# Four-block trunk: RWKV mixer, FFN, gated attention, mixture of experts

A Trainium2 kernel in Tile, and a series of changes to it. Each change is traced through the code, then its result is given.

The kernel keeps the 256 tokens' residual in two SBUF tiles `res[0]` and `res[1]` and runs RWKV, FFN, attention and expert stages over it, each adding its output to `res`. Weights stream from HBM through rotating `raw` tiles and are split into high and low `F32R` parts, so that TensorE can form near-fp32 products in PSUM. All PSUM tiles share one tag `ps` with eight slots of one bank each, and the scheduler derives waits from tile accesses and slot releases. The expert stage gathers tokens by one-hot matmuls and runs eight experts unrolled; if `top`, the largest slot position, is 128 or more, an `Else` arm runs a further `For_i` loop over the experts. `finish` then computes the final RMS statistics, scales `res` by them and by the gains that `last_gains()` spreads over PSUM, and sends the result to `out`.

## The inputs

The reference program's inputs, by name, type and shape:

~~~text
x: float32 [1, 256, 1024]
norm_g: float32 [2, 2, 1024]
final_g: float32 [1024]
rwkv_mu: float32 [1, 6, 1024]
rwkv_w_rkv: float32 [1, 3, 1024, 1024]
rwkv_w0: float32 [1, 1024]
rwkv_w1: float32 [1, 1024, 64]
rwkv_w2: float32 [1, 64, 1024]
rwkv_a0: float32 [1, 1024]
rwkv_a1: float32 [1, 1024, 64]
rwkv_a2: float32 [1, 64, 1024]
rwkv_g1: float32 [1, 1024, 128]
rwkv_g2: float32 [1, 128, 1024]
rwkv_k_k: float32 [1, 1024]
rwkv_k_a: float32 [1, 1024]
rwkv_r_k: float32 [1, 16, 64]
rwkv_gn_g: float32 [1, 1024]
rwkv_gn_b: float32 [1, 1024]
rwkv_w_o: float32 [1, 1024, 1024]
fox_w_in: float32 [1, 1024, 4112]
fox_b_f: float32 [1, 16]
fox_q_gain: float32 [1, 64]
fox_k_gain: float32 [1, 64]
fox_w_o: float32 [1, 1024, 1024]
ffn_w_gu: float32 [1, 1024, 7168]
ffn_w_down: float32 [1, 3584, 1024]
moe_w_router: float32 [1, 1024, 8]
moe_w_gu: float32 [1, 8, 1024, 7168]
moe_w_down: float32 [1, 8, 3584, 1024]
~~~

## The kernel

This version passes the check below. Parts that the changes do not touch are left out, as marked.

~~~python
import math
from contextlib import ExitStack
import numpy as np
import concourse.bass as bass
import concourse.tile as tile
from concourse import mybir
from concourse._compat import with_exitstack
F32 = mybir.dt.float32
F32R = mybir.dt.float32r
I32 = mybir.dt.int32
AF = mybir.ActivationFunctionType
ALU = mybir.AluOpType
AX = mybir.AxisListType
PSUM = bass.MemoryType.PSUM
DRAM = bass.MemoryType.DRAM
D = 1024
T = 256
H = 16
HD = 64
F = 3584
E = 8
KB = D // 128
FB = F // 128
NU = 45
OPT = dict(
# ... lines 26 to 45 left out
NRA = 3
NRB = 4
NWH = 4
NWL = 3
N_EARLY = 62
AHEAD = 200
GN_EPS = 64e-5
RMS_EPS = 1e-6
DECAY_C = math.exp(-0.5)
_C = {}
# ... lines 56 to 60 left out
CW = _off
C_RWKV = (0, _C["odd16"][1])
C_FOX = (_C["tri_full"][0], _C["amask"][1])
C_MOE = (_C["tri_strict"][0], CW)
# ... lines 65 to 69 left out
    def put(n, a):
        c[:, _C[n][0]:_C[n][1]] = a
# ... lines 72 to 88 left out
def bcast_rows(ap1d, n, off, parts=128):
    return bass.AP(tensor=ap1d.tensor, offset=ap1d.offset + off, ap=[[0, parts], [1, n]])
@with_exitstack
def tile_trunk(ctx: ExitStack, tc: tile.TileContext, x, norm_g, final_g, mu, w_rkv, w0, w1, w2, a0, a1, a2,
# ... lines 93 to 95 left out
    cpool = ctx.enter_context(tc.tile_pool(name="cpool", bufs=1))
    spool = ctx.enter_context(tc.tile_pool(name="spool", bufs=2))
    psum = ctx.enter_context(tc.tile_pool(name="psum", bufs=8, space=PSUM))
    dpool = ctx.enter_context(tc.tile_pool(name="dpool", bufs=1, space=DRAM))
    def ps(name="ps"):
        return psum.tile([128, 512], F32, name=name, tag="ps")
    res = [cpool.tile([128, D], F32, name=f"res{t}") for t in range(2)]
    nc.sync.dma_start(res[0], x[0, 0:128, :])
    ctile = {}
    def load_consts(pool, rng):
        t = pool.tile([128, rng[1] - rng[0]], F32, name=f"C{rng[0]}")
        nc.scalar.dma_start(t, cst[:, rng[0]:rng[1]])
        ctile[rng] = t
    def cc(n, lo=0, hi=None, parts=slice(0, 128)):
        a, b = _C[n]
        for rng, t in ctile.items():
            if rng[0] <= a and b <= rng[1]:
                return t[parts, a - rng[0] + lo:(b if hi is None else a + hi) - rng[0]]
        raise KeyError(n)
# ... lines 115 to 117 left out
    epsr = cpool.tile([128, 1], F32, name="epsr")
    nc.gpsimd.memset(epsr, GN_EPS)
    epsq = cpool.tile([128, 1], F32, name="epsq")
    nc.gpsimd.memset(epsq, RMS_EPS)
    NV = 12
    vstack = ExitStack()
    vstack.enter_context(tc.using_default_side("right"))
    vrow = vstack.enter_context(tc.tile_pool(name="vrowp", bufs=1)).tile([NV, D], F32, name="vrow")
# ... lines 126 to 129 left out
    vt = cpool.tile([128, KB, NV], F32, name="vt")
# ... lines 131 to 135 left out
    def vcol(row, k):
        return vt[:, k, row:row + 1]
    kpn = lambda w: w.rearrange("(k p) n -> p k n", p=128)
    class Weights:
        def __init__(self, free, sp, specs, la):
            self.free, self.sp, self.specs, self.la = list(free), sp, specs, la
            self.once = None
            self.raw, self.out = [], []
            self.nd = self.nsp = self.ng = 0
        def load(self):
            while self.free and self.nd < len(self.specs):
                src, (a, w) = self.specs[self.nd]
                pool = self.free.pop(0)
                t = pool.tile([128, a, w], F32, name="raw", tag="raw")
# ... lines 150 to 152 left out
        def more(self, pool, n, once=False):
            if once:
                self.once = pool
            self.free += [pool] * n
            self.load()
        def split_ahead(self):
            self.load()
            while self.nsp < min(self.ng + self.la, len(self.specs)):
                self.split_next()
        def split_next(self):
            t, pool = self.raw.pop(0)
            hl = [sp.tile(list(t.shape), F32R, name=nm, tag=nm) for sp, nm in zip(self.sp, ("wh", "wl"))]
            split(t, *hl)
            self.out.append(hl)
            self.nsp += 1
            if pool is not self.once:
                self.free.append(pool)
            self.load()
        def get(self):
            self.load()
            while self.nsp < min(self.ng + 1 + self.la, len(self.specs)):
                self.split_next()
            self.ng += 1
            return self.out.pop(0)
    def split(src, hi, lo):
        nc.scalar.copy(hi, src)
        nc.vector.tensor_tensor(lo, src, hi.bitcast(F32), ALU.subtract)
    def mm3(o, lh, ll, rh, rl, first, last):
        nc.tensor.matmul(o, lh, rh, start=first, stop=False)
        nc.tensor.matmul(o, lh, rl, start=False, stop=False)
        nc.tensor.matmul(o, ll, rh, start=False, stop=last)
    def mm3s(o, wh, wl, xh, xl, first, last):
        nc.tensor.matmul(o, wh, xh, start=first, stop=False)
        nc.tensor.matmul(o, wh, xl, start=False, stop=False)
        nc.tensor.matmul(o, wl, xh, start=False, stop=last)
    def rms_stats(t):
        ss = spool.tile([128, 2], F32, name="ss", tag="ss", bufs=4)
        for i in range(2):
            nc.scalar.activation(ps("junk"), res[t][:, i * 512:(i + 1) * 512], AF.Square, accum_out=ss[:, i:i + 1])
        rs = spool.tile([128, 1], F32, name="rs", tag="rs", bufs=4)
        nc.vector.tensor_scalar(rs, ss[:, 1:2], 1.0 / D, RMS_EPS, ALU.mult, ALU.add)
        nc.scalar.activation(rs, ss[:, 0:1], AF.Sqrt, bias=rs, scale=1.0 / D)
        nc.vector.reciprocal(rs, rs)
        return rs
    def rms_T(uT, grow, t):
        n = KB // len(uT)
        rs = rms_stats(t)
        for hf in range(2):
            xn = spool.tile([128, 512], F32, name="xn", tag="xn")
            nc.scalar.activation(xn, res[t][:, hf * 512:(hf + 1) * 512], AF.Copy, scale=rs)
            p = ps("ptr")
            for j in range(4):
                nc.tensor.transpose(p[:, j * 128:(j + 1) * 128], xn[:, j * 128:(j + 1) * 128], ident)
            for i in range(4 // n):
                k = hf * 4 + i * n
                nc.vector.tensor_tensor(
                    uT[k // n][:, :, t * 128:(t + 1) * 128],
                    p[:, i * n * 128:(i + 1) * n * 128].rearrange("p (j t) -> p j t", t=128),
                    vt[:, k:k + n, grow:grow + 1].to_broadcast([128, n, 128]), ALU.mult)
    class Norm:
        def __init__(self, grow, u32, uh=None, ul=None):
            self.grow, self.u32, self.uh, self.ul = grow, u32, uh, ul
            self.rs, self.ss, self.late = [None] * 2, {}, []
        def stat(self, t, hf):
            if hf == 0 and t not in self.ss:
                self.ss[t] = spool.tile([128, 2], F32, name="ss", tag="ss", bufs=4)
            junk = ps("junk") if self.grow is not None else spool.tile([128, 512], F32, name="junk", tag="xn")
            nc.scalar.activation(junk, res[t][:, hf * 512:(hf + 1) * 512], AF.Square, accum_out=self.ss[t][:, hf:hf + 1])
        def scale(self, t):
            if self.rs[t] is None:
                self.rs[t] = spool.tile([128, 1], F32, name="rs", tag="rs", bufs=4)
            rs, ss = self.rs[t], self.ss[t]
            nc.vector.tensor_scalar(rs, ss[:, 1:2], 1.0 / D, RMS_EPS, ALU.mult, ALU.add)
            nc.scalar.activation(rs, ss[:, 0:1], AF.Sqrt, bias=rs, scale=1.0 / D)
            nc.vector.reciprocal(rs, rs)
        def rows(self, t, hf):
            ts = slice(t * 128, (t + 1) * 128)
            p = ps("ptr")
            for j in range(4):
                k = hf * 4 + j
                nc.tensor.transpose(p[:, j * 128:(j + 1) * 128], res[t][:, k * 128:(k + 1) * 128], ident)
            u = self.u32[hf][:, :, ts]
            nc.vector.tensor_tensor(u, p.rearrange("p (j t) -> p j t", t=128),
                                    vt[:, hf * 4:hf * 4 + 4, self.grow:self.grow + 1].to_broadcast([128, 4, 128]),
                                    ALU.mult)
            if self.uh is not None:
                split(u, self.uh[hf][:, :, ts], self.ul[hf][:, :, ts])
        def added(self, t, hf):
            self.flush()
            self.late.append((t, hf))
        def flush(self):
            for t, hf in self.late:
                with tc.high_priority(offset=AHEAD):
                    self.rows(t, hf)
                    self.stat(t, hf)
                    if hf == 1:
                        self.scale(t)
            self.late = []
        def all(self):
            for t in range(2):
                for hf in range(2):
                    self.added(t, hf)
            self.flush()
        def across(self, pool):
            p = ps("prs")
            for t in range(2):
                nc.tensor.matmul(p[:, t * 128:(t + 1) * 128], self.rs[t].to_broadcast([128, 128]), ident,
                                 start=True, stop=True)
            rsb = pool.tile([128, T], F32, name="rsb")
            nc.vector.tensor_copy(rsb, p[:, 0:T])
            return rsb
    def norm_tiles(pool):
        return [[pool.tile([128, 4, T], F32 if n == "u32" else F32R, name=f"{n}{i}", tag=f"{n}{i}") for i in range(2)]
                for n in ("u32", "uh", "ul")]
    def add_res(t, nh, p):
        cs = slice(nh * 512, (nh + 1) * 512)
        with tc.high_priority(offset=AHEAD):
            nc.vector.tensor_tensor(res[t][:, cs], res[t][:, cs], p, ALU.add)
    def out_proj_part(pw, W, k0, a, lhs, norm=None):
        ws = [W.get() for _ in range(2)]
        for t in range(2):
            for nh in range(2):
# ... lines 275 to 277 left out
                if k0 + a == KB:
                    add_res(t, nh, pw[t][nh])
                    norm.added(t, nh)
    def sq_specs(w, a, n0=0, nhs=2):
        return [(kpn(w)[:, i * a:(i + 1) * a, n0 + nh * 512:n0 + (nh + 1) * 512], (a, 512))
                for nh in range(nhs) for i in range(KB // a)]
    def op_specs(w, a):
        return [(kpn(w)[:, i * a:(i + 1) * a, nh * 512:(nh + 1) * 512], (a, 512))
                for i in range(KB // a) for nh in range(2)]
    dn_view = lambda w: w.rearrange("(c k p) n -> c p k n", p=128, k=2)
    def ffn_specs():
        sp = []
        for c in range(7):
            for gu in range(2):
                for kh in range(2):
                    n0 = gu * F + c * 512
                    sp.append((kpn(ff_gu[0])[:, kh * 4:kh * 4 + 4, n0:n0 + 512], (4, 512)))
        return sp + [(dn_view(ff_dn[0])[c], (2, D)) for c in range(14)]
# ... lines 296 to 303 left out
    CH = [(0, 1024), (1024, 1024), (2048, 1024), (3072, 512)]
# ... lines 305 to 313 left out
    def rwkv():
        es = ExitStack()
        qpool = es.enter_context(tc.tile_pool(name="rq", bufs=8))
        xpool = es.enter_context(tc.tile_pool(name="rx", bufs=2))
        mpool = es.enter_context(tc.tile_pool(name="rm", bufs=2))
        wsp = es.enter_context(tc.tile_pool(name="rws", bufs=OPT["sb"]))
        upool = es.enter_context(tc.tile_pool(name="ru", bufs=OPT["nu"]))
        lpool = es.enter_context(tc.tile_pool(name="rl", bufs=2))
        wraw = es.enter_context(tc.tile_pool(name="rwr", bufs=4))
        U2 = lambda shape, name, dt=F32: upool.tile(shape, dt, name=name, tag="u")
# ... lines 324 to 330 left out
        def mark(*key):
            done[key] = now[0]
        def free(n, kind):
            stock[kind].extend([now[0]] * n)
        def last(n, *key):
            calls[key] = calls.get(key, 0) + 1
            return calls[key] == n
# ... lines 338 to 408 left out
        hw = lpool.tile([65, T], F32, name="hw", bufs=1)
        ha = lpool.tile([65, T], F32, name="ha", bufs=1)
        hg = lpool.tile([128, T], F32, name="hg", bufs=1)
        nc.gpsimd.memset(hw[64:65, :], 1.0)
        nc.gpsimd.memset(ha[64:65, :], 1.0)
        def lora_w(parts, name):
            w = qpool.tile([128, KB, 128], F32, name=name, tag="Q")
            wm = qpool.tile([128, KB, 128], F32, name=name + "m", tag="Q")
# ... lines 417 to 464 left out
        def mixed(key, n):
# ... lines 466 to 470 left out
            for i in range(4):
                yield "W", ("d", i)
                if i % pair == 0:
                    yield "Q" if key == "k" else "U", 1 if whole else 2
                    tiles = [pool.tile([128, 2 * pair, T], F32 if whole else F32R, name=f"x{key}{nm}",
# ... lines 476 to 502 left out
        def wload(i):
            raw[i] = wraw.tile([128, 2, 512], F32, name="raw", tag="raw")
            nc.sync.dma_start(raw[i], specs[i][0])
        def loads():
            for i in range(len(specs)):
                if i >= 4:
                    yield "W", ("rawfree", i - 4)
                yield "D", (1.46,), "i"
                wload(i)
                mark("raw", i)
        def weights():
            ns = []
            for i, key in enumerate(wkey):
# ... lines 516 to 525 left out
                hi, lo = (wsp.tile([128, 2, 512], F32R, name=nm, tag=nm) for nm in ("wh", "wl"))
# ... lines 527 to 532 left out
        def mm(o, x, w, first, last):
            if w[1] is None:
                nc.tensor.matmul(o, x[0], w[0], start=first, stop=last)
            else:
                mm3(o, x[0], x[1], w[0], w[1], first, last)
# ... lines 538 to 580 left out
        def bonus(nh, t):
            yield "W", ("v", nh), ("bsum", nh, t)
            yield "G", cost_g(512)
            v = vsb[nh, t]
            nc.gpsimd.tensor_tensor(h3(v), h3(v), bsum[nh, t][:, :, None].to_broadcast([128, 8, HD]), ALU.mult)
            mark("bonus", nh, t)
        def bc_tile(src, nh, name):
            b = U2([128, 512], name)
            nc.scalar.dma_start(b, bcast_rows(src, 512, nh * 512))
            return b
        nhc = {}
        def decay_w(nh):
# ... lines 593 to 605 left out
            PC[nh] = lpool.tile([64, 8, 4], F32, name="PC", tag="PC")
            Mab[nh] = mpool.tile([64, 4, 8, 64], F32, name="Mab")
            nhc[nh] = w2s, a2s, kkb, kab, rkb
            mark("dw", nh)
        def operands(nh, t):
# ... lines 611 to 647 left out
            rn = lpool.tile([128, 8], F32, name="rn")
# ... lines 649 to 681 left out
            for par in range(2):
                Q[nh, t, par] = qpool.tile([128, 4, 2, 128], F32, name="Q", tag="Q")
# ... lines 684 to 696 left out
            bsum[nh, t] = lpool.tile([128, 8], F32, name="bs", tag=f"bs{nh}{t}", bufs=1)
# ... lines 698 to 712 left out
        BKT = {}
# ... lines 714 to 753 left out
        def solve(nh):
# ... lines 755 to 758 left out
            dU, dW = (dpool.tile([2, 32, 32, 32], F32, name=f"{n}{nh}") for n in ("dU", "dW"))
# ... lines 760 to 764 left out
            U = xpool.tile([128, 32, 32], F32, name="U", tag="x4")
            W = U2([128, 16, 32], "W")
# ... lines 767 to 774 left out
            for s in range(1, 31):
                n, w = (s + 1) // 2, 31 - s
                yield "V", 0.25 + 2 * n * w / 960
                tm = lpool.tile([128, 128], F32, name="tm", tag="tm", bufs=2)
# ... lines 779 to 790 left out
            w22 = xpool.tile([32, 32, 32], F32, name="w22", tag="x4")
# ... lines 792 to 823 left out
        def chain(nh, par):
            g3 = lambda a: h3(a)[:, par:8:2, :]
            yield "W", ("v", nh)
            for c in range(4):
# ... lines 828 to 844 left out
                if c < 3:
                    yield "G", cost_g(256), "i"
                    sp = lpool.tile([64, 4, 64], F32, name="sp", tag="sp", bufs=3)
                    nc.gpsimd.tensor_tensor(sp, g3(v)[0:64], PCb, ALU.mult)
                yield "A", cost_a(256)
                rh = lpool.tile([64, 256], F32, name="rh", tag="rh", bufs=3)
# ... lines 851 to 858 left out
                if c < 3:
# ... lines 860 to 866 left out
                    tmp = lpool.tile([64, 4, 64], F32, name="st", tag="st", bufs=2)
# ... lines 868 to 878 left out
                if last(2, "chain", nh, c):
                    free(3, "U")
        def gates(nh):
            yield "W", OPT["gateg"]
            yield "U", 4
# ... lines 884 to 902 left out
        def finish(nh, t):
            yield "W", ("chain", nh, 0, 2 * t + 1), ("chain", nh, 1, 2 * t + 1), ("gate", nh), ("bonus", nh, t)
            y = yt[nh, t]
            yield "U", 4
            st = lpool.tile([128, 16], F32, name="gst", tag="gst", bufs=3)
            mean, rstd = st[:, 0:8], st[:, 8:16]
            yield "V", 2 * cost_v(512) + 0.07
            nc.vector.tensor_reduce(mean, h3(y), AX.X, ALU.add)
            nc.vector.tensor_scalar(mean, mean, 1.0 / HD, None, ALU.mult)
            nc.vector.tensor_tensor(h3(y), h3(y), mean[:, :, None].to_broadcast([128, 8, HD]), ALU.subtract)
            yield "A", cost_a(512)
            sq = U2([128, 512], "ysq")
            nc.scalar.activation(sq, y, AF.Square)
            yield "V", cost_v(512), "i"
            nc.vector.tensor_tensor(y, y, gnb[nh], ALU.mult)
            yield "V", cost_v(512)
            nc.vector.tensor_reduce(rstd, h3(sq), AX.X, ALU.add)
            yield "A", 0.2, "q"
            nc.scalar.activation(rstd, rstd, AF.Sqrt, bias=epsr[:, 0:1], scale=1.0 / HD)
            yield "V", 0.07 + 2 * cost_v(512)
            nc.vector.reciprocal(rstd, rstd)
            nc.vector.tensor_tensor(h3(y), h3(y), rstd[:, :, None].to_broadcast([128, 8, HD]), ALU.mult)
            nc.vector.tensor_tensor(y, y, vsb[nh, t], ALU.add)
            yield "B", 1
            yield "P", 0.44
            p = ps("pz")
            ts = slice(t * 128, (t + 1) * 128)
            for j in range(4):
                nc.tensor.transpose(p[:, j * 128:(j + 1) * 128], y[:, j * 128:(j + 1) * 128], ident)
            yield "V", 0.85
            z = U2([128, 4, 128], "z")
            for j in range(4):
                nc.vector.scalar_tensor_tensor(z[:, j, :], p[:, j * 128:(j + 1) * 128], vcol(10, nh * 4 + j),
                                               gT[nh, j // 2][:, j % 2, ts], ALU.add, ALU.mult)
            free(1, "B")
            zh[nh, t] = U2([128, 4, 128], f"zh{nh}{t}", F32R)
            zl[nh, t] = U2([128, 4, 128], f"zl{nh}{t}", F32R)
            yield "A", cost_a(512)
            nc.scalar.copy(zh[nh, t], z)
            yield "V", cost_v(512)
            nc.vector.tensor_tensor(zl[nh, t], z, zh[nh, t].bitcast(F32), ALU.subtract)
            free(6 if last(2, "fin", nh) else 4, "U")
            mark("fin", nh, t)
# ... lines 946 to 984 left out
    def ffn(W, npool, next_norm):
        es = ExitStack()
        pool = es.enter_context(tc.tile_pool(name="ff", bufs=1, reuse_waits="tile"))
# ... lines 988 to 991 left out
        rot = es.enter_context(tc.tile_pool(name="ffr", bufs=2, reuse_waits="tile"))
        hh = [pool.tile([128, 4, T], F32R, name=f"hh{c}") for c in range(7)]
        hl = [pool.tile([128, 4, T], F32R, name=f"hl{c}") for c in range(7)]
        late = []
        for c in range(7):
# ... lines 997 to 1009 left out
            for t in range(2):
                sg = spool.tile([128, 512], F32, name="sg", tag="xn")
                nc.scalar.activation(sg, pgu[0][t], AF.Silu, scale=norm.rs[t])
                hm = rot.tile([128, 512], F32, name="hm")
                nc.vector.scalar_tensor_tensor(hm, pgu[1][t], norm.rs[t], sg, ALU.mult, ALU.mult)
                def transposes(c=c, t=t, hm=hm):
                    p = ps("pht")
                    for j in range(4):
                        nc.tensor.transpose(p[:, j * 128:(j + 1) * 128], hm[:, j * 128:(j + 1) * 128], ident)
                    ts = slice(t * 128, (t + 1) * 128)
                    split(p.rearrange("p (j t) -> p j t", j=4), hh[c][:, :, ts], hl[c][:, :, ts])
# ... lines 1021 to 1043 left out
    def fox(W, npool, norm, norm2):
        es = ExitStack()
        pool = es.enter_context(tc.tile_pool(name="fx", bufs=1, reuse_waits="tile"))
        rot = es.enter_context(tc.tile_pool(name="fxr", bufs=2, reuse_waits="tile"))
        load_consts(pool, C_FOX)
        wf = pool.tile([128, KB, H], F32, name="wf")
        nc.gpsimd.dma_start(wf, kpn(f_w_in[0])[:, :, 4 * D:4 * D + H])
        bfb = pool.tile([128, H], F32, name="bfb")
        nc.gpsimd.dma_start(bfb, bcast_rows(f_bf, H, 0))
        gains = pool.tile([64, 2], F32, name="gains")
# ... lines 1054 to 1058 left out
        qT = pool.tile([65, H, T], F32, name="qT")
        kT = pool.tile([65, H, T], F32, name="kT")
        nc.gpsimd.memset(qT[64:65], 1.0)
        lf = pool.tile([128, 2, H], F32, name="lf")
        def forget():
            for t in range(2):
# ... lines 1065 to 1069 left out
                z = rot.tile([128, H], F32, name="fz")
                nc.vector.scalar_tensor_tensor(z, p[:, 0:H], rs[t], bfb, ALU.mult, ALU.add)
                e = rot.tile([128, H], F32, name="fe")
# ... lines 1073 to 1076 left out
        def cumul():
# ... lines 1078 to 1080 left out
            ct = pool.tile([H, T], F32, name="ct")
            nc.vector.tensor_scalar(ct, p[0:H, 0:T], -1.0, None, ALU.mult)
            dc = dpool.tile([1, H, T], F32, name="dc")
# ... lines 1084 to 1096 left out
        def qk_norm(t, pp):
            sq = ps("sq")
            nc.scalar.activation(sq, pp, AF.Square, scale=rs[t])
            rq = rot.tile([128, 8], F32, name="rsq")
# ... lines 1101 to 1104 left out
            qn = rot.tile([128, 512], F32, name="qn", tag="qn", bufs=4)
# ... lines 1106 to 1117 left out
        vtm = [pool.tile([128, D], F32, name=f"vtm{t}") for t in range(2)]
        oh = [None] * 2
        ol = [pool.tile([128, 4, T], F32R, name=f"ol{i}") for i in range(2)]
        ogs = []
        def og():
# ... lines 1123 to 1129 left out
            s = pool.tile([128, 2, T], F32, name=f"og{len(ogs)}")
# ... lines 1131 to 1134 left out
        S, ST, PO = {}, {}, {}
        def scores(h):
# ... lines 1137 to 1139 left out
            s = S[h] = rot.tile([128, 384], F32, name="s", tag="qn", bufs=4)
            m = rot.tile([128, 4], F32, name="m", tag="m", bufs=4)
            for i, (a, b) in enumerate(((0, 128), (128, 384))):
                mk = cc("amask", 128, 256) if i == 0 else cc("amask")
                nc.vector.tensor_tensor_reduce(out=s[:, a:b], in0=pS[:, a:b], in1=mk, scale=1.0, scalar=-3e38,
                                               op0=ALU.add, op1=ALU.max, accum_out=m[:, i:i + 1])
            nc.vector.tensor_scalar(m[:, 0:2], m[:, 0:2], -1.0, None, ALU.mult)
            for i, (a, b) in enumerate(((0, 128), (128, 384))):
                nc.scalar.activation(s[:, a:b], s[:, a:b], AF.Exp, bias=m[:, i:i + 1], accum_out=m[:, 2 + i:3 + i])
            nc.vector.reciprocal(m[:, 2:4], m[:, 2:4])
            for i, (a, b) in enumerate(((0, 128), (128, 384))):
                nc.vector.tensor_scalar(s[:, a:b], s[:, a:b], m[:, 2 + i:3 + i], 0.5, ALU.mult, ALU.mult)
        def probT(h):
            s = S.pop(h)
            pT = ps("pT")
            for j in range(3):
                nc.tensor.transpose(pT[:, j * 128:(j + 1) * 128], s[:, j * 128:(j + 1) * 128], ident)
            ST[h] = rot.tile([128, 384], F32, name="sT", tag="sT", bufs=3)
            nc.scalar.copy(ST[h], pT[:, 0:384])
        def values(h):
# ... lines 1160 to 1162 left out
            po, sT = PO[pair], ST.pop(h)
            hs, r = slice(h * 64, (h + 1) * 64), slice(hx * 64, hx * 64 + 64)
            nc.tensor.matmul(po[r, 0:T], vtm[0][:, hs], sT[:, 0:256], start=True, stop=False)
            nc.tensor.matmul(po[r, 128:T], vtm[1][:, hs], sT[:, 256:384], start=False, stop=True)
            if hx == 1:
                of = rot.tile([128, T], F32, name="of")
                nc.vector.scalar_tensor_tensor(of, ogs[pair // 2][:, pair % 2, :], 1.0, po[:, 0:T], ALU.add, ALU.mult)
                if pair % 4 == 0:
                    oh[pair // 4] = npool.tile([128, 4, T], F32R, name=f"oh{pair // 4}", tag=f"u32{pair // 4}")
                split(of, oh[pair // 4][:, pair % 4, :], ol[pair // 4][:, pair % 4, :])
        pend = None
        for gi, dst in ((1, kT), (0, qT)):
            for nh in range(2):
                qns = tokmajor(qk_norm)
                if pend is None:
                    forget()
                else:
                    if gi == 1:
                        cumul()
                        rsb = norm.across(pool)
                    qk_T(*pend)
                pend = (dst, gi, nh, qns)
        for nh in range(2):
            tokmajor(lambda t, pp: nc.scalar.activation(vtm[t][:, nh * 512:(nh + 1) * 512], pp, AF.Copy, scale=rs[t]))
            if nh == 0:
                qk_T(*pend)
        pw = None
        for step in range(H + 3):
# ... lines 1191 to 1198 left out
            if step == 12:
                norm2.u32 = [npool.tile([128, 4, T], F32, name=f"mu32{i}", tag=f"ul{i}") for i in range(2)]
                pw = [[ps("pwo") for _ in range(2)] for _ in range(2)]
                out_proj_part(pw, W, 0, 4, lambda k, t: (oh[0][:, k % 4, t * 128:(t + 1) * 128],
                                                         ol[0][:, k % 4, t * 128:(t + 1) * 128]))
        out_proj_part(pw, W, 4, 4, lambda k, t: (oh[1][:, k % 4, t * 128:(t + 1) * 128],
                                                 ol[1][:, k % 4, t * 128:(t + 1) * 128]), norm2)
        norm2.flush()
        es.close()
    def moe(W, npool, mpool, norm, last_gains, finish):
        es = ExitStack()
        mob = es.enter_context(tc.tile_pool(name="mob", bufs=NRB, reuse_waits="tile"))
        hpool = es.enter_context(tc.tile_pool(name="mhp", bufs=3, reuse_waits="tile"))
        W.more(hpool, 3, once=True)
        W.more(mob, NRB)
        pool = es.enter_context(tc.tile_pool(name="mo", bufs=1, reuse_waits="tile"))
        gate = pool.tile([128, 2, E], F32, name="gate")
        pos = pool.tile([128, 2, E], F32, name="pos")
        rot = es.enter_context(tc.tile_pool(name="mor", bufs=2, reuse_waits="tile"))
        small = lambda shape, name: pool.tile(shape, F32, name=name)
        prep = ExitStack()
        prep.enter_context(tc.high_priority(offset=AHEAD))
        lg, rk = small([128, 2, E], "lg"), small([128, 2, E], "rk")
        m1, m2, sel, tm = (small([128, 2, E], n) for n in ("m1", "m2", "sel", "tmE"))
        vv = small([128, 4, 2], "vv")
        B4 = [128, E, E]
        for t in range(2):
            p = ps("plg")
            for k in range(KB):
                nc.tensor.matmul(p[:, 0:E], norm.u32[k // 4][:, k % 4, t * 128:(t + 1) * 128], wr[:, k, :],
                                 start=(k == 0), stop=(k == KB - 1))
            nc.vector.tensor_scalar(lg[:, t, :], p[:, 0:E], norm.rs[t], None, ALU.mult)
            other = lg[:, t, None, :].to_broadcast(B4)
            mine = lg[:, t, :, None].to_broadcast(B4)
            gt, eq = (spool.tile([128, 512], F32, name=n, tag="xn")[:, 0:E * E].rearrange("p (a b) -> p a b", a=E)
                      for n in ("gt", "eq"))
# ... lines 1235 to 1247 left out
        uh, ul = ([npool.tile([128, D], F32R, name=f"m{n}{t}", tag=f"{n}{t}") for t in range(2)] for n in ("uh", "ul"))
        for hf in range(2):
            cs = slice(hf * 512, (hf + 1) * 512)
            p = ps("pgb")
            for j in range(4):
                nc.tensor.matmul(p[:, j * 128:(j + 1) * 128],
                                 vt[:, hf * 4 + j, 3:4].to_broadcast([128, 128]), ident, start=True, stop=True)
            for t in range(2):
                u = spool.tile([128, 512], F32, name="mu_", tag="xn")
                nc.vector.scalar_tensor_tensor(u, res[t][:, cs], norm.rs[t], p, ALU.mult, ALU.mult)
                split(u, uh[t][:, cs], ul[t][:, cs])
        def gates():
            nc.vector.tensor_scalar(m1, rk, 0.0, None, ALU.is_equal)
            nc.vector.tensor_scalar(m2, rk, 1.0, None, ALU.is_equal)
# ... lines 1262 to 1269 left out
            nc.vector.tensor_tensor(vv[:, 2, :], vv[:, 2, :], vv[:, 3, :], ALU.mult)
            nc.vector.tensor_tensor(gate, m1, vv[:, 3, :, None].to_broadcast([128, 2, E]), ALU.mult)
            nc.vector.tensor_tensor(tm, m2, vv[:, 2, :, None].to_broadcast([128, 2, E]), ALU.mult)
            nc.vector.tensor_tensor(gate, gate, tm, ALU.add)
        p = ps("pcn")
        for t in range(2):
            nc.tensor.matmul(p[:, 0:E], cc("ones"), sel[:, t, :], start=(t == 0), stop=(t == 1))
        cnti = pool.tile([1, E], I32, name="cnti")
# ... lines 1278 to 1280 left out
        fold = pool.tile([128, 128], F32R, name="fold")
# ... lines 1282 to 1284 left out
        slots = pool.tile([128, 2, 128], F32, name="slots")
        prep.close()
        def gather(pcols, shorts):
            n = len(pcols)
            ohs = npool.tile([128, 2, 2, 2, 128], F32R, name="ohs", tag="u320")
            for i in range(n):
                nc.vector.scalar_tensor_tensor(slots[:, i, :], cc("half"), shorts[i], cc("iota"), ALU.mult, ALU.add)
            for t in range(2):
                for i in range(n):
                    nc.vector.tensor_scalar(ohs[:, 0, t, i, :], cc("iota"), pcols[i](t), None, ALU.is_equal)
                    nc.vector.tensor_scalar(ohs[:, 1, t, i, :], slots[:, i, :], pcols[i](t), None, ALU.is_equal)
            g = rot.tile([128, KB, 2, 128, 2], F32R, name="xg", bufs=1)
            for part, src in enumerate((uh, ul)):
                for k2 in range(4):
                    p = ps("pgx")
                    for j in range(2):
                        k = k2 * 2 + j
                        for t in range(2):
                            nc.tensor.matmul(p[:, j * n * 128:(j + 1) * n * 128], src[t][:, k * 128:(k + 1) * 128],
                                             ohs[:, 0, t, 0:n, :], start=(t == 0), stop=(t == 1))
                    nc.scalar.copy(g[:, k2 * 2:k2 * 2 + 2, 0:n, :, part],
                                   p[:, 0:2 * n * 128].rearrange("p (j i t) -> p j i t", j=2, i=n))
            po = ps("poh")
            for i in range(n):
                for t in range(2):
                    nc.tensor.transpose(po[:, (i * 2 + t) * 128:(i * 2 + t + 1) * 128], ohs[:, 1, t, i, :].bitcast(F32),
                                        ident)
            ohT = rot.tile([128, 2, 2, 128], F32R, name="ohT")
            nc.scalar.copy(ohT[:, 0:n], po[:, 0:n * 256].rearrange("p (i t s) -> p i t s", i=n, t=2))
            return ohT, g
        def mm(o, l, r, first=False, last=False):
            nc.tensor.matmul(o, l, r, start=first, stop=last, skip_group_check=True)
        def pair(W, many, blocks, lhs, out, arms, todo):
            ws = [W.get() for _ in range(2)]
            def passes(short):
# ... lines 1320 to 1338 left out
        def folded(p, b):
            gc = npool.tile([128, 512], F32R, name="gc", tag=f"u32{b}")
            nc.scalar.copy(gc, p)
            return lambda short: short and mm(p, fold, gc, last=True)
        def up_chunk(c, W, g, i, many, todo, arms):
            n0, w = CH[c]
            nb, a = w // 512, 2048 // w
            todo, arms = list(todo), list(arms)
            pgu, sgs, pht = [], [], []
            def first_half():
                for b in range(nb):
                    sg = spool.tile([128, 512], F32, name="sg", tag="xn")
                    nc.scalar.activation(sg, pgu[0][b], AF.Silu)
                    sgs.append(sg)
            def second_half():
                for b in range(nb):
                    nc.vector.tensor_tensor(sgs[b], sgs[b], pgu[1][b], ALU.mult)
            def transposes(is_short):
                pht[:] = pht or [ps("pht") for _ in range(nb)]
                for b in range(nb):
                    for j in range(4):
                        o, x = pht[b][:, j * 128:(j + 1) * 128], sgs[b][:, j * 128:(j + 1) * 128]
                        if is_short:
                            mm(o, x, evens, True, True)
                        else:
                            nc.tensor.transpose(o, x, ident)
            def parts():
                for b in range(nb):
                    h = hidden(n0 // 512 + b)
                    split(pht[b].rearrange("p (j t) -> p j t", j=4), h[:, :, :, 0], h[:, :, :, 1])
            for gu in range(2):
                p = [ps("pgu") for _ in range(nb)]
                pgu.append(p)
                for q in range(KB // a // 2):
                    blocks = [(ti, j, (q * 2 + ti) * a + j) for ti in range(2) for j in range(a)]
                    pair(W, many, blocks, lambda k: g[:, k, i], p, arms.pop(0) if arms else [],
                         ([first_half] if gu == 1 and q == 0 else []) + (todo.pop(0) if todo else []))
                arms = [[folded(x, b) for b, x in enumerate(p)] + (arms.pop(0) if arms else [])]
            return [[second_half], [parts]], [arms[0], [transposes]]
        def down(W, many, todo, arms):
            acc = [ps("acc") for _ in range(2)]
            todo, arms = list(todo), list(arms)
            for q in range(7):
                blocks = [(ti, j, (q * 2 + ti) * 2 + j) for ti in range(2) for j in range(2)]
                pair(W, many, blocks, lambda f: hidden(f // 4)[:, f % 4], acc, arms.pop(0) if arms else [],
                     todo.pop(0) if todo else [])
            return acc
        def scatter(acc, ohT, i, gcol):
            y = [npool.tile([128, 2, 512], F32R, name="y", tag=f"u32{nh}") for nh in range(2)]
            for nh in range(2):
                split(acc[nh], y[nh][:, 0], y[nh][:, 1])
            for t in range(2):
                for nh in range(2):
                    cs = slice(nh * 512, (nh + 1) * 512)
                    p = ps("psc")
                    nc.tensor.matmul(p, ohT[:, i, t, :], y[nh][:, 0], start=True, stop=False)
                    nc.tensor.matmul(p, ohT[:, i, t, :], y[nh][:, 1], start=False, stop=True)
                    nc.vector.scalar_tensor_tensor(res[t][:, cs], p, gcol(t), res[t][:, cs], ALU.mult, ALU.add)
        hx = []
        def hidden(c):
            while len(hx) <= c:
                t = (hpool if hx else pool).tile([128, 2, 4, 128, 2], F32R, name="hx", tag="raw" if hx else "hx")
                hx.extend((t[:, 0], t[:, 1]))
            return hx[c]
        def most():
            mx = pool.tile([128, 1], F32, name="mx")
            nc.vector.tensor_reduce(mx, pos.rearrange("p t e -> p (t e)"), AX.X, ALU.max)
            p = ps("pmx")
            nc.tensor.transpose(p[0:1, 0:128], mx, ident)
            mi = pool.tile([1, 1], F32, name="mi")
            nc.vector.tensor_reduce(mi, p[0:1, 0:128], AX.X, ALU.max)
            mii = pool.tile([1, 1], I32, name="mii")
            nc.vector.tensor_copy(mii, mi)
            return nc.values_load(mii, min_val=0, max_val=T - 1)
        ec = pool.tile([128, 1], F32, name="ec")
        nc.gpsimd.memset(ec, 0.0)
        pcol = lambda e: lambda t: pos[:, t, e:e + 1]
        with tc.high_priority(offset=AHEAD):
            g = gather([pcol(0), pcol(1)], [short[:, 0:1], short[:, 1:2]])
        todo, arms = [[gates]], []
        for e in range(E):
            many = nc.values_load(cnti[0:1, e:e + 1], engines=(mybir.EngineType.PE,), min_val=0, max_val=T)
            for c in range(len(CH)):
                todo, arms = up_chunk(c, W, g[1], e % 2, many, todo, arms)
            nxt = {}
            if e % 2 == 1 and e + 1 < E:
                todo.append([lambda: nxt.update(g=gather([pcol(e + 1), pcol(e + 2)], [short[:, e + 1:e + 2], short[:, e + 2:e + 3]]))])
            acc = down(W, many, todo, arms)
            todo, arms = [[lambda acc=acc, o=g[0], e=e: scatter(acc, o, e % 2, lambda t: gate[:, t, e:e + 1])]], []
            g = nxt.get("g", g)
            if e == 0:
                top = most()
        for fs in todo:
            for f in fs:
                f()
        nc.scalar.activation(small([128, 1], "pre"), acc[1][:, 0:1], AF.Sqrt, bias=epsq, scale=0.0)
        with tc.If(top < 128) as arm:
            finish(last_gains())
        with arm.Else():
            with tc.For_i(0, E, 1) as e:
                pick = rot.tile([128, 2, E], F32, name="pick")
                prod = rot.tile([128, 2, E], F32, name="prod")
                pg = rot.tile([128, 2, 2], F32, name="pg")
                for t in range(2):
                    nc.vector.tensor_scalar(pick[:, t, :], cc("iota", 0, E), ec, None, ALU.is_equal)
# ... lines 1444 to 1447 left out
                nc.vector.tensor_scalar(pg[:, 0, :], pg[:, 0, :], 128.0, None, ALU.subtract)
                g = gather([lambda t: pg[:, 0, t:t + 1]], [cc("iota", 0, 1)])
                dyn = lambda w: w[0, bass.ds(e, 1)].rearrange("o d n -> (o d) n")
                W2 = Weights([wraw] * NRA + [mob] * NRB, W.sp, expert_specs(dyn(m_gu), dyn(m_dn)), 2)
                todo, arms = [], []
                for c in range(len(CH)):
                    todo, arms = up_chunk(c, W2, g[1], 0, None, todo, arms)
                scatter(down(W2, None, todo, arms), g[0], 0, lambda t: pg[:, 1, t:t + 1])
            finish(last_gains())
        es.close()
    if "rwkv" in stages:
        with tc.manual_schedule():
            rwkv()
    wes = ExitStack()
    tpool = lambda name, bufs: tc.tile_pool(name=name, bufs=bufs, reuse_waits="tile")
    fpool = wes.enter_context(tpool("fn", 1))
    wraw = wes.enter_context(tpool("wraw", NRA))
    specs = []
    if "ffn" in stages:
        specs += ffn_specs()
    if "fox" in stages:
        specs += fox_specs()
    if "moe" in stages:
        for e in range(E):
            specs += expert_specs(m_gu[0, e], m_dn[0, e])
    wsp = [wes.enter_context(tpool("wsph", NWH)), wes.enter_context(tpool("wspl", NWL))]
    W = Weights([wraw] * NRA, wsp, specs, 2)
    W.load()
    mpool = wes.enter_context(tpool("mn", 1))
    wr = mpool.tile([128, KB, E], F32, name="wr")
    load_consts(mpool, C_MOE)
    nc.gpsimd.dma_start(wr, kpn(m_wr[0]))
    fin = Norm(None, None)
    def last_gains():
        ps_ = []
        if "fin" in stages:
            for hf in range(2):
                p = ps("pfg")
                for j in range(4):
                    nc.tensor.matmul(p[:, j * 128:(j + 1) * 128],
                                     vt[:, hf * 4 + j, 11:12].to_broadcast([128, 128]), ident, start=True, stop=True)
                ps_.append(p)
        return ps_
    def finish(gains):
        for t in range(2):
            if "fin" in stages:
                for hf in range(2):
                    fin.stat(t, hf)
                fin.scale(t)
            for hf in range(2):
                cs = slice(hf * 512, (hf + 1) * 512)
                o = res[t][:, cs]
                if "fin" in stages:
                    nc.vector.scalar_tensor_tensor(o, o, fin.rs[t], gains[hf], ALU.mult, ALU.mult)
                nc.sync.dma_start(out[0, t * 128:(t + 1) * 128, cs], o)
    norm_moe = Norm(3, None)
    next_norm = lambda: Norm(2, *norm_tiles(fpool))
    if "ffn" in stages:
        norm_fox = ffn(W, fpool, next_norm)
    else:
        norm_fox = next_norm()
        norm_fox.all()
    if "fox" in stages:
        fox(W, fpool, norm_fox, norm_moe)
    else:
        norm_moe.u32 = [fpool.tile([128, 4, T], F32, name=f"mu32{i}", tag=f"ul{i}") for i in range(2)]
        norm_moe.all()
    if "moe" in stages:
        moe(W, fpool, mpool, norm_moe, last_gains, finish)
    if "moe" not in stages:
        finish(last_gains())
    wes.close()
_INS = ['x', 'norm_g', 'final_g', 'rwkv_mu', 'rwkv_w_rkv', 'rwkv_w0', 'rwkv_w1', 'rwkv_w2', 'rwkv_a0', 'rwkv_a1',
        'rwkv_a2', 'rwkv_g1', 'rwkv_g2', 'rwkv_k_k', 'rwkv_k_a', 'rwkv_r_k', 'rwkv_gn_g', 'rwkv_gn_b', 'rwkv_w_o',
        'fox_w_in', 'fox_b_f', 'fox_q_gain', 'fox_k_gain', 'fox_w_o', 'ffn_w_gu', 'ffn_w_down',
        'moe_w_router', 'moe_w_gu', 'moe_w_down']
_OUTS = [((1, 256, 1024), 'float32')]
def kernel(**inputs):
    import numpy as _np
    import concourse.bacc as _bacc
    import concourse.tile as _tile
    from concourse import mybir as _mybir
    from concourse.bass_utils import run_bass_kernel_spmd as _run
    nc = _bacc.Bacc("TRN2", target_bir_lowering=False, num_devices=1)
    arrays, args = {}, []
    for name in _INS + ['consts']:
        a = make_consts() if name == 'consts' else _np.ascontiguousarray(inputs[name])
        arrays[f"in_{name}_dram"] = a
        args.append(nc.dram_tensor(f"in_{name}_dram", a.shape, _mybir.dt.from_np(a.dtype), kind="ExternalInput").ap())
    for i, (shape, dtype) in enumerate(_OUTS):
        dt = _mybir.dt.from_np(_np.dtype(dtype))
        args.append(nc.dram_tensor(f"out_{i}_dram", shape, dt, kind="ExternalOutput").ap())
    with _tile.TileContext(nc) as tc:
        tile_trunk(tc, *args)
    r = _run(nc, [arrays], core_ids=[0])
    return r.results[0]["out_0_dram"]
~~~

## The check

Each version is built for the chip and then run in the instruction-level simulator with its race detector on. The run must end, and the outputs must be finite and agree with the reference within bounds. A version can fail by a data race (a PSUM bank conflict among them), a semaphore race, a deadlock, NaN or inf, wrong values, a read of memory that it has not written, or a refusal by the build. The simulator fills memory that was never written with NaN and refuses most reads of bytes that still belong to an earlier tile. Tile gives a tile its slot at its first write; tiles of one tag take their slots in the order in which the code first writes them, while other ready work may be reordered; a deadlock over slots is found when the kernel is built.

## Change 1, to the kernel above

~~~diff
--- before.py
+++ after.py
@@ -216,8 +216,8 @@
         def stat(self, t, hf):
             if hf == 0 and t not in self.ss:
                 self.ss[t] = spool.tile([128, 2], F32, name="ss", tag="ss", bufs=4)
-            junk = ps("junk") if self.grow is not None else spool.tile([128, 512], F32, name="junk", tag="xn")
-            nc.scalar.activation(junk, res[t][:, hf * 512:(hf + 1) * 512], AF.Square, accum_out=self.ss[t][:, hf:hf + 1])
+            nc.scalar.activation(ps("junk"), res[t][:, hf * 512:(hf + 1) * 512], AF.Square,
+                                 accum_out=self.ss[t][:, hf:hf + 1])
         def scale(self, t):
             if self.rs[t] is None:
                 self.rs[t] = spool.tile([128, 1], F32, name="rs", tag="rs", bufs=4)
@@ -1415,7 +1415,7 @@
         pcol = lambda e: lambda t: pos[:, t, e:e + 1]
         with tc.high_priority(offset=AHEAD):
             g = gather([pcol(0), pcol(1)], [short[:, 0:1], short[:, 1:2]])
-        todo, arms = [[gates]], []
+        todo, arms, gains = [[gates]], [], []
         for e in range(E):
             many = nc.values_load(cnti[0:1, e:e + 1], engines=(mybir.EngineType.PE,), min_val=0, max_val=T)
             for c in range(len(CH)):
@@ -1423,6 +1423,8 @@
             nxt = {}
             if e % 2 == 1 and e + 1 < E:
                 todo.append([lambda: nxt.update(g=gather([pcol(e + 1), pcol(e + 2)], [short[:, e + 1:e + 2], short[:, e + 2:e + 3]]))])
+            if e == E - 1:
+                todo += [[], [lambda: gains.extend(last_gains())]]
             acc = down(W, many, todo, arms)
             todo, arms = [[lambda acc=acc, o=g[0], e=e: scatter(acc, o, e % 2, lambda t: gate[:, t, e:e + 1])]], []
             g = nxt.get("g", g)
@@ -1433,7 +1435,7 @@
                 f()
         nc.scalar.activation(small([128, 1], "pre"), acc[1][:, 0:1], AF.Sqrt, bias=epsq, scale=0.0)
         with tc.If(top < 128) as arm:
-            finish(last_gains())
+            finish(gains)
         with arm.Else():
             with tc.For_i(0, E, 1) as e:
                 pick = rot.tile([128, 2, E], F32, name="pick")
@@ -1453,7 +1455,7 @@
                 for c in range(len(CH)):
                     todo, arms = up_chunk(c, W2, g[1], 0, None, todo, arms)
                 scatter(down(W2, None, todo, arms), g[0], 0, lambda t: pg[:, 1, t:t + 1])
-            finish(last_gains())
+            finish(gains)
         es.close()
     if "rwkv" in stages:
         with tc.manual_schedule():
~~~

The change sends the final norm's `junk` to PSUM, issues `last_gains()` once during the last expert's `down`, and passes the resulting `gains` to `finish` in both arms of the `tc.If`. Two things are to be checked: whether the eight `ps` slots suffice for the `Else` loop with both `pfg` tiles held, and whether `gains` is filled, outside any conditional block, before `finish` reads it.

`psum` has `bufs=8`, and every `ps(...)` call shares the tag `ps`. At `e == 7`, `todo` holds `[second_half]` and `[parts]`; the two appended entries put the lambda fourth, so `down` passes it to `pair` at `q == 3`. The `pfg` tiles thus precede the loop's tiles in code, and tiles of one tag are first written in that order. The loop body calls `gather`, which alone writes eight `pgx` tiles and one `poh`: nine tiles spread over all eight slots. A control-flow block starts only when as many slots are free as its body uses.

The loop therefore asks for eight, while 8 - 2 = 6 are free. The `pfg` slots return after `scalar_tensor_tensor` in `finish(gains)`. In the `Else` arm that call follows the loop and needs `fin.rs`, computed from the `res` that the loop's `scatter` updates. The loop waits for the `pfg` tiles, and their readers wait for the loop.

`gains` itself is filled while `down` is traced, outside both arms. The build stops at the loop block.

Verdict: it deadlocks.

Result: the version deadlocked.

~~~text
DeadlockException: Deadlock detected!
Tile pgx_16042 (needed by I-16012, BassTileLoopBlock from kernel.py::1440) is waiting for a slot of tag 'ps' of pool 'psum' (bufs=8); only 2 of that tag's slots are held (by pfg_15812, pfg_15817), but this control-flow block can't start until as many are free as its body uses.
If the tiles on a line above must be live at the same time, raise bufs= for their tag or give some of them another tag.
  line 1542, in kernel: with _tile.TileContext(nc) as tc:
~~~

## Change 2, to the kernel above

~~~diff
--- before.py
+++ after.py
@@ -216,8 +216,8 @@
         def stat(self, t, hf):
             if hf == 0 and t not in self.ss:
                 self.ss[t] = spool.tile([128, 2], F32, name="ss", tag="ss", bufs=4)
-            junk = ps("junk") if self.grow is not None else spool.tile([128, 512], F32, name="junk", tag="xn")
-            nc.scalar.activation(junk, res[t][:, hf * 512:(hf + 1) * 512], AF.Square, accum_out=self.ss[t][:, hf:hf + 1])
+            nc.scalar.activation(ps("junk"), res[t][:, hf * 512:(hf + 1) * 512], AF.Square,
+                                 accum_out=self.ss[t][:, hf:hf + 1])
         def scale(self, t):
             if self.rs[t] is None:
                 self.rs[t] = spool.tile([128, 1], F32, name="rs", tag="rs", bufs=4)
@@ -1415,7 +1415,7 @@
         pcol = lambda e: lambda t: pos[:, t, e:e + 1]
         with tc.high_priority(offset=AHEAD):
             g = gather([pcol(0), pcol(1)], [short[:, 0:1], short[:, 1:2]])
-        todo, arms = [[gates]], []
+        todo, arms, gains = [[gates]], [], []
         for e in range(E):
             many = nc.values_load(cnti[0:1, e:e + 1], engines=(mybir.EngineType.PE,), min_val=0, max_val=T)
             for c in range(len(CH)):
@@ -1423,6 +1423,8 @@
             nxt = {}
             if e % 2 == 1 and e + 1 < E:
                 todo.append([lambda: nxt.update(g=gather([pcol(e + 1), pcol(e + 2)], [short[:, e + 1:e + 2], short[:, e + 2:e + 3]]))])
+            if e == E - 1:
+                todo += [[], [lambda: gains.extend(last_gains())]]
             acc = down(W, many, todo, arms)
             todo, arms = [[lambda acc=acc, o=g[0], e=e: scatter(acc, o, e % 2, lambda t: gate[:, t, e:e + 1])]], []
             g = nxt.get("g", g)
@@ -1453,7 +1455,7 @@
                 for c in range(len(CH)):
                     todo, arms = up_chunk(c, W2, g[1], 0, None, todo, arms)
                 scatter(down(W2, None, todo, arms), g[0], 0, lambda t: pg[:, 1, t:t + 1])
-            finish(last_gains())
+            finish(gains)
         es.close()
     if "rwkv" in stages:
         with tc.manual_schedule():
~~~

The change moves the final norm's `junk` to PSUM and fills `gains` during the last expert's `down`; the `Else` arm passes `gains` to `finish`, while the `If` arm still calls `last_gains()`. Two things are to be checked: whether the queued `last_gains()` runs before `down` returns, and whether the `pfg` tiles in `gains` keep and release their `ps` slots consistently whichever arm runs.

For `e == 7` the last `up_chunk` returns `[[second_half], [parts]]`, and `e + 1 < E` is false, so no gather is queued. `todo += [[], [lambda: gains.extend(last_gains())]]` makes four entries. `down` pops one a trip while any are left, so the lambda goes to `pair` at `q == 3`, well before `return acc`. From there two of the eight `ps` slots belong to the `pfg` tiles in `gains`.

The `If` arm writes two `pfg` tiles of its own and reads only those. The tiles in `gains` are read by `finish(gains)` in the `Else` arm alone, after `tc.For_i(0, E, 1)`. Those reads need `fin.rs`, which comes from the `res` that the loop's `scatter` updates, so they cannot precede the loop.

The loop's `gather` writes eight `pgx` and one `poh`, and so uses all eight slots. The loop block cannot start until eight are free; six are. The two others return only after the reads behind the loop. The circle is closed when the kernel is built, whichever arm a run would take.

Verdict: it deadlocks.

Result: the version deadlocked.

~~~text
DeadlockException: Deadlock detected!
Tile pgx_16052 (needed by I-16022, BassTileLoopBlock from kernel.py::1440) is waiting for a slot of tag 'ps' of pool 'psum' (bufs=8); only 2 of that tag's slots are held (by pfg_15812, pfg_15817), but this control-flow block can't start until as many are free as its body uses.
If the tiles on a line above must be live at the same time, raise bufs= for their tag or give some of them another tag.
  line 1542, in kernel: with _tile.TileContext(nc) as tc:
~~~

## Change 3, to the kernel above

~~~diff
--- before.py
+++ after.py
@@ -216,8 +216,8 @@
         def stat(self, t, hf):
             if hf == 0 and t not in self.ss:
                 self.ss[t] = spool.tile([128, 2], F32, name="ss", tag="ss", bufs=4)
-            junk = ps("junk") if self.grow is not None else spool.tile([128, 512], F32, name="junk", tag="xn")
-            nc.scalar.activation(junk, res[t][:, hf * 512:(hf + 1) * 512], AF.Square, accum_out=self.ss[t][:, hf:hf + 1])
+            nc.scalar.activation(ps("junk"), res[t][:, hf * 512:(hf + 1) * 512], AF.Square,
+                                 accum_out=self.ss[t][:, hf:hf + 1])
         def scale(self, t):
             if self.rs[t] is None:
                 self.rs[t] = spool.tile([128, 1], F32, name="rs", tag="rs", bufs=4)
~~~

The change makes `Norm.stat` write its unused squares to a `ps("junk")` PSUM tile in every case, where the final norm used an `xn` tile of `spool`. Two things are to be checked: whether `spool`'s `xn` tiles still rotate safely without that user, and whether each `junk` tile in `finish` can get one of the eight `ps` slots while both `pfg` tiles are held.

`stat` took an `xn` tile only where `self.grow` is `None`, and `fin = Norm(None, None)` is such a norm. Its `junk` tiles had no reader and came last in each arm, after any `sg` of that arm and after every `mu_` and `gt`/`eq`. Without them the tag `xn` keeps its two slots of 2 KiB, since `sg` has the same `[128, 512]` shape. The tiles that remain are written in the same order, and each waits for the tile it waited for before or for an earlier one, so the rotation holds.

`finish(last_gains())` evaluates its argument first, so two `pfg` tiles take slots, then four `junk` tiles follow. Even with none released that is 2 + 4 = 6 of eight. Each `junk` is 512 fp32 values, one 2 KiB bank, and its writer reads only `res`; the Trainium skill's page "PSUM — Partial Sum Buffer" lets ScalarE write 4-byte types there.

In the `Else` arm both kinds come after the loop's `ps` tiles in code. `acc`, `psc` and `pmx` have their last readers before the conditional, and the `If` arm's tiles have their last accesses inside that arm, so the loop finds all eight slots free.

Verdict: it passes the check.

Result: the version passed the check.

## Change 4, to the kernel above

~~~diff
--- before.py
+++ after.py
@@ -1205,7 +1205,7 @@
                                                  ol[1][:, k % 4, t * 128:(t + 1) * 128]), norm2)
         norm2.flush()
         es.close()
-    def moe(W, npool, mpool, norm, last_gains, finish):
+    def moe(W, npool, mpool, norm, last_stats):
         es = ExitStack()
         mob = es.enter_context(tc.tile_pool(name="mob", bufs=NRB, reuse_waits="tile"))
         hpool = es.enter_context(tc.tile_pool(name="mhp", bufs=3, reuse_waits="tile"))
@@ -1432,9 +1432,8 @@
             for f in fs:
                 f()
         nc.scalar.activation(small([128, 1], "pre"), acc[1][:, 0:1], AF.Sqrt, bias=epsq, scale=0.0)
-        with tc.If(top < 128) as arm:
-            finish(last_gains())
-        with arm.Else():
+        last_stats()
+        with tc.If(top > 127):
             with tc.For_i(0, E, 1) as e:
                 pick = rot.tile([128, 2, E], F32, name="pick")
                 prod = rot.tile([128, 2, E], F32, name="prod")
@@ -1453,7 +1452,7 @@
                 for c in range(len(CH)):
                     todo, arms = up_chunk(c, W2, g[1], 0, None, todo, arms)
                 scatter(down(W2, None, todo, arms), g[0], 0, lambda t: pg[:, 1, t:t + 1])
-            finish(last_gains())
+            last_stats()
         es.close()
     if "rwkv" in stages:
         with tc.manual_schedule():
@@ -1478,28 +1477,12 @@
     load_consts(mpool, C_MOE)
     nc.gpsimd.dma_start(wr, kpn(m_wr[0]))
     fin = Norm(None, None)
-    def last_gains():
-        ps_ = []
+    def last_stats():
         if "fin" in stages:
-            for hf in range(2):
-                p = ps("pfg")
-                for j in range(4):
-                    nc.tensor.matmul(p[:, j * 128:(j + 1) * 128],
-                                     vt[:, hf * 4 + j, 11:12].to_broadcast([128, 128]), ident, start=True, stop=True)
-                ps_.append(p)
-        return ps_
-    def finish(gains):
-        for t in range(2):
-            if "fin" in stages:
+            for t in range(2):
                 for hf in range(2):
                     fin.stat(t, hf)
                 fin.scale(t)
-            for hf in range(2):
-                cs = slice(hf * 512, (hf + 1) * 512)
-                o = res[t][:, cs]
-                if "fin" in stages:
-                    nc.vector.scalar_tensor_tensor(o, o, fin.rs[t], gains[hf], ALU.mult, ALU.mult)
-                nc.sync.dma_start(out[0, t * 128:(t + 1) * 128, cs], o)
     norm_moe = Norm(3, None)
     next_norm = lambda: Norm(2, *norm_tiles(fpool))
     if "ffn" in stages:
@@ -1513,10 +1496,27 @@
         norm_moe.u32 = [fpool.tile([128, 4, T], F32, name=f"mu32{i}", tag=f"ul{i}") for i in range(2)]
         norm_moe.all()
     if "moe" in stages:
-        moe(W, fpool, mpool, norm_moe, last_gains, finish)
+        moe(W, fpool, mpool, norm_moe, last_stats)
     if "moe" not in stages:
-        finish(last_gains())
+        last_stats()
     wes.close()
+    if "fin" in stages:
+        gains = []
+        for hf in range(2):
+            p = ps("pfg")
+            for j in range(4):
+                nc.tensor.matmul(p[:, j * 128:(j + 1) * 128],
+                                 vt[:, hf * 4 + j, 11:12].to_broadcast([128, 128]), ident, start=True, stop=True)
+            gains.append(p)
+    opool = ctx.enter_context(tc.tile_pool(name="out", bufs=4))
+    for t in range(2):
+        for hf in range(2):
+            cs = slice(hf * 512, (hf + 1) * 512)
+            o = res[t][:, cs]
+            if "fin" in stages:
+                o = opool.tile([128, 512], F32, name="o")
+                nc.vector.scalar_tensor_tensor(o, res[t][:, cs], fin.rs[t], gains[hf], ALU.mult, ALU.mult)
+            nc.sync.dma_start(out[0, t * 128:(t + 1) * 128, cs], o)
 _INS = ['x', 'norm_g', 'final_g', 'rwkv_mu', 'rwkv_w_rkv', 'rwkv_w0', 'rwkv_w1', 'rwkv_w2', 'rwkv_a0', 'rwkv_a1',
         'rwkv_a2', 'rwkv_g1', 'rwkv_g2', 'rwkv_k_k', 'rwkv_k_a', 'rwkv_r_k', 'rwkv_gn_g', 'rwkv_gn_b', 'rwkv_w_o',
         'fox_w_in', 'fox_b_f', 'fox_q_gain', 'fox_k_gain', 'fox_w_o', 'ffn_w_gu', 'ffn_w_down',
~~~

The change computes the final statistics before the conditional, repeats them inside `tc.If(top > 127)` after the overflow loop, and moves the gain matmuls, scaling and output DMAs after `wes.close()`. Two things are to be checked: whether `fin.rs` matches the final `res` whether or not the block runs, and whether `opool`'s `o` tiles take bytes that every earlier tile there has released on both paths.

`for fs in todo` runs expert 7's `scatter` before the first `last_stats()`, so `fin.rs` is computed from the `res` left by all eight experts. With `top` at 127 or less, nothing changes `res` afterwards. Otherwise the loop's `scatter` adds to it, and the second `last_stats()` runs inside the block. `t not in self.ss` and `self.rs[t] is None` are false by then, so the same tiles are rewritten: `accum_out` sets both columns, as it does on the fresh `ss`, and `tensor_scalar` starts `rs` anew. `spool` stays open and the loop takes no `ss` or `rs` tile, so `fin.rs` matches on both paths.

`opool` has four slots of 2 KiB for four `o` tiles, 8 KiB; closing `wraw` alone returned three slots of 8 KiB. It opens after `wes.close()`, and a new tile waits for the releases of earlier tiles in its bytes. The conditional is scheduled as one unit, and every `o` write comes after it, since it reads the `fin.rs` that the block rewrites; those waits then cover the accesses inside it, and if it is skipped, the last accesses lie before it. No `o` slot is reused, and the four DMAs cover 256 × 1024. The `pfg` tiles come after the loop's `ps` tiles in code, so they hold no slot that the loop needs.

Verdict: it passes the check.

Result: the version passed the check.
